# A change to a kernel

A Trainium2 kernel in Tile. Each change is traced through the code before it is run; then its result is given, and at the end why.

## The inputs

From the reference program:

~~~python
D_MODEL = 1024
BATCH = 1
SEQ = 512
DEPTH = 1
GDN_HEADS = 8
GDN_DK = 128
GDN_DV = 128
GDN_CONV = 4
GDN_CHUNK = 64
FOX_HEADS = 8
FOX_DH = 128
FOX_BLOCK = 128
D_FF = 4 * D_MODEL
EPS = 1e-6
GDN_QK_W = GDN_HEADS * GDN_DK
GDN_V_W = GDN_HEADS * GDN_DV
FOX_W = FOX_HEADS * FOX_DH
IN_SPLITS = (GDN_QK_W, GDN_QK_W, GDN_V_W, GDN_V_W, GDN_HEADS, GDN_HEADS,
             FOX_W, FOX_W, FOX_W, FOX_HEADS, D_MODEL, D_MODEL)
N_IN = sum(IN_SPLITS)
kernel_name = "hybrid_gdn_fox_gated_merge_block"
_drawn_inputs = setup_inputs
def setup_inputs(seed: int = 0) -> dict:
    key = jax.random.key(seed)
    ks = jax.random.split(key, 20)
    f32 = jnp.float32
    def nrm(k, shape, fan_in):
        return jax.random.normal(k, shape, f32) * (fan_in ** -0.5)
    def gain(k, shape):
        return 1.0 + 0.02 * jax.random.normal(k, shape, f32)
    dt = jnp.exp(jax.random.uniform(ks[5], (DEPTH, GDN_HEADS), f32,
                                    minval=float(np.log(1e-3)), maxval=float(np.log(1e-1))))
    return {
        "x": jax.random.normal(ks[0], (BATCH, SEQ, D_MODEL), f32),
        "norm_mix_g": gain(ks[1], (DEPTH, D_MODEL)),
        "w_in": nrm(ks[2], (DEPTH, D_MODEL, N_IN), D_MODEL),
        "gdn_conv_w": nrm(ks[3], (DEPTH, GDN_CONV, 2 * GDN_QK_W + GDN_V_W), GDN_CONV),
        "gdn_a_log": jnp.log(jax.random.uniform(ks[4], (DEPTH, GDN_HEADS), f32, minval=1.0, maxval=16.0)),
        "gdn_dt_bias": dt + jnp.log(-jnp.expm1(-dt)),
        "gdn_norm_g": gain(ks[6], (DEPTH, GDN_DV)),
        "fox_q_norm_g": gain(ks[7], (DEPTH, FOX_DH)),
        "fox_k_norm_g": gain(ks[8], (DEPTH, FOX_DH)),
        "fox_f_bias": jax.random.uniform(ks[9], (DEPTH, FOX_HEADS), f32, minval=2.0, maxval=6.0),
        "w_proj_gdn": nrm(ks[10], (DEPTH, GDN_V_W, D_MODEL), GDN_V_W),
        "w_proj_fox": nrm(ks[11], (DEPTH, FOX_W, D_MODEL), FOX_W),
        "w_out": nrm(ks[12], (DEPTH, D_MODEL, D_MODEL), D_MODEL),
        "norm_mlp_g": gain(ks[13], (DEPTH, D_MODEL)),
        "w_up": nrm(ks[14], (DEPTH, D_MODEL, D_FF), D_MODEL),
        "w_down": nrm(ks[15], (DEPTH, D_FF, D_MODEL), D_FF),
    }
def setup_inputs(seed=0):
    import zlib
    import numpy as np
    out = dict(_drawn_inputs(seed))
    spreads = {}
    factors = {'norm_mix_g': 4.378,
     'gdn_norm_g': 8.0,
     'fox_q_norm_g': 8.0,
     'fox_k_norm_g': 8.0,
     'norm_mlp_g': 12.158}
    for name, (base, spread) in spreads.items():
        noise = np.random.default_rng([zlib.crc32(name.encode()), seed]).standard_normal(out[name].shape)
        drawn = base * np.exp(spread * noise) if base else spread * noise
        out[name] = __import__('jax').numpy.asarray(drawn.astype(out[name].dtype))
    for name, factor in factors.items():
        out[name] = (out[name] * factor).astype(out[name].dtype)
    return out
~~~

## The kernel

This version passes the check below. Parts that the changes do not touch are left out, as marked.

~~~python
from contextlib import ExitStack
import concourse.bass as bass
import concourse.tile as tile
from concourse import mybir
from concourse.masks import (make_causal_mask, make_identity,
                             make_lower_triangular, make_upper_triangular)
F32 = mybir.dt.float32
F32R = mybir.dt.float32r
AF = mybir.ActivationFunctionType
ALU = mybir.AluOpType
AX = mybir.AxisListType
PSUM = bass.MemoryType.PSUM
DRAM = bass.MemoryType.DRAM
P = 128
T = 512
D = 1024
KT = D // P
H = 8
NCH = T // P
EPS = 1e-6
NPG = 34
NMM = 3
NZX = 5
DC = 2
NWARM = 10
NZ1 = 5
LA_RAW = 3
LA_SPLIT = 2
INV_STEP = 2500
def hybrid_block(tc, a, out):
    nc = tc.nc
    ctx = ExitStack()
    cp = ctx.enter_context(tc.tile_pool(name="cp", bufs=1))
    pgp = ctx.enter_context(tc.tile_pool(name="pgp", bufs=NPG))
    up = ctx.enter_context(tc.tile_pool(name="up", bufs=1))
    wraw = ctx.enter_context(tc.tile_pool(name="wraw", bufs=3))
    whl = ctx.enter_context(tc.tile_pool(name="whl", bufs=4))
    rwp = ctx.enter_context(tc.tile_pool(name="rwp", bufs=3))
    atp = ctx.enter_context(tc.tile_pool(name="atp", bufs=1))
    sbp = ctx.enter_context(tc.tile_pool(name="sbp", bufs=1))
    smp = ctx.enter_context(tc.tile_pool(name="smp", bufs=8))
    pmm = ctx.enter_context(tc.tile_pool(name="pmm", bufs=NMM, space=PSUM))
    pat = ctx.enter_context(tc.tile_pool(name="pat", bufs=8 - NMM, space=PSUM))
    drp = ctx.enter_context(tc.tile_pool(name="drp", bufs=1, space=DRAM))
    n_names = [0]
    def nm(s):
        n_names[0] += 1
        return f"{s}_{n_names[0]}"
    TAGS = {"bias": 2, "p": 2, "pTs": 2, "junk": 2, "proj": 3}
    TAGS_OF = {"relu": "proj", "asq": "junk", "z": "proj", "sg": "proj", "sq": "junk"}
    def page(dt=F32, s="pg"):
        tag = TAGS_OF.get(s, s)
        if tag in TAGS:
            return pgp.tile([P, T], dt, tag=tag, name=nm(s), bufs=TAGS[tag])
        return pgp.tile([P, T], dt, tag="pg", name=nm(s))
    def const(shape, s, dt=F32):
        return cp.tile(shape, dt, tag=s, name=s)
    def small(n, s="sm"):
        return smp.tile([P, n], F32, tag="sm", name=nm(s))
    def mmps(s="mm"):
        return pmm.tile([P, T], F32, tag="mm", name=nm(s))
    def atps(s="at"):
        return pat.tile([P, T], F32, tag="at", name=nm(s))
    def v3(ap, n):
        return ap.rearrange("p (a b) -> p a b", a=n)
    def bc(ap, n):
        return ap.unsqueeze(2).to_broadcast(list(ap.shape) + [n])
    def cs(c):
        return slice(c * P, (c + 1) * P)
    mm = nc.tensor.matmul
    vec, act, pool = nc.vector, nc.scalar, nc.gpsimd
    def transposes(src, s):
        pt = atps(s)
        for c in range(NCH):
            nc.tensor.transpose(pt[:, cs(c)], src[:, cs(c)], ident)
        return pt
    tasks = []
    def tick():
        for t in list(tasks):
            try:
                next(t)
            except StopIteration:
                tasks.remove(t)
    def finish(*which):
        while any(t in tasks for t in which):
            tick()
    def start(gen):
        tasks.append(gen)
        return gen
    seq = [("w_ab", 0)] + [("w_z", i) for i in range(NZ1)]
    for g in range(2):
        if g:
            seq += [("w_z", i) for i in range(NZ1, H)]
        seq += [("w_gdn", g * 12 + i) for i in range(12)]
        seq += [("w_fox", g * 12 + i) for i in range(12)]
    seq += [("w_ga", i) for i in range(KT)] + [("w_pg", i) for i in range(KT)]
    for i in range(KT):
        seq += [("w_gb", i), ("w_pf", i)]
    seq += [("w_o", i) for i in range(KT)]
    NF = 4
    NS = 32 // NF
    for st_ in range(NS + 1):
        if st_ < NS:
            seq += [("w_u", st_ * NF + i) for i in range(NF)]
        if st_ > 0:
            seq += [("w_d", (st_ - 1) * 4 + i) for i in range(4)]
    raws, units = [], []
    pos = [0]
    def prefetch_raw(n):
        while len(raws) < min(len(seq), n):
            nme, i = seq[len(raws)]
            w = 256 if nme == "w_ab" else D
            raw = wraw.tile([P, D], F32, tag="raw", name=nm("raw"))
            cuts = [slice(0, 512), slice(512, D)] if 0 < len(raws) < 3 else [slice(0, w)]
            for c in cuts:
                nc.sync.dma_start(raw[:, c], a[nme][i][:, c])
            raws.append((raw, cuts))
    def prefetch_split(n):
        while len(units) < min(len(seq), n):
            raw, cuts = raws[len(units)]
            hi = whl.tile([P, D], F32R, tag="hi", name=nm("hi"))
            if not units:
                h3 = v3(hi[:, 0:512], KT)
                r3 = v3(raw[:, 0:256], KT)
                act.copy(h3[:, :, 0:32], r3)
                vec.tensor_tensor(h3[:, :, 32:64], r3, h3[:, :, 0:32].bitcast(F32), op=ALU.subtract)
                units.append((hi, None))
                continue
            lo = whl.tile([P, D], F32R, tag="lo", name=nm("lo"))
            for c in cuts:
                act.copy(hi[:, c], raw[:, c])
                vec.tensor_tensor(lo[:, c], raw[:, c], hi[:, c].bitcast(F32), op=ALU.subtract)
            units.append((hi, lo))
    def unit(nme):
        n = pos[0]
        assert seq[n][0] == nme, (seq[n], nme)
        pos[0] += 1
        prefetch_raw(n + 1 + LA_RAW)
        prefetch_split(n + 1 + LA_SPLIT)
        return units[n]
    def dense(nme, rhi, rlo, cols=P):
        hi, lo = unit(nme)
        ps = mmps()
        o = ps[:cols, :]
        for k in range(KT):
            w = hi[:, k * cols:(k + 1) * cols]
            mm(o, w, rhi(k), start=(k == 0), stop=False)
            mm(o, w, rlo(k), start=False, stop=False)
        tick()
        for k in range(KT):
            mm(o, lo[:, k * cols:(k + 1) * cols], rhi(k), start=False, stop=(k == KT - 1))
        return ps
    def split(src, scale=None, dst=None):
        hi, lo = dst or (page(F32R, "hi")[:, :], page(F32R, "lo")[:, :])
        if scale is None:
            act.copy(hi, src)
            vec.tensor_tensor(lo, src, hi.bitcast(F32), op=ALU.subtract)
        else:
            act.activation(hi, src, AF.Copy, scale=scale)
            vec.scalar_tensor_tensor(lo, src, scale, hi.bitcast(F32),
                                     op0=ALU.mult, op1=ALU.subtract)
        return hi, lo
    ones = const([P, P], "ones")
    vec.memset(ones, 1.0)
    warm = const([P, 1], "warm")
    act.copy(warm, ones[:, 0:1])
    expo = const([P, 16], "expo")
    vec.memset(expo, -0.5)
    ident = const([P, P], "ident")
    make_identity(nc, ident)
    pw = atps("warm")
    for _ in range(NWARM):
        mm(pw[:, 0:P], ones, ones, start=True, stop=True)
    def small_in(name, shape, eng=None):
        t = const(shape, "c_" + name)
        (eng or nc.sync).dma_start(t, a[name])
        return t
    def small_row(name, n):
        t = const([P, n], "c_" + name)
        nc.sync.dma_start(t, a[name].partition_broadcast(P))
        return t
# ... lines 182 to 194 left out
    fk_g = small_in("fox_k_norm_g", [P, 1])
    mlp_g = small_in("norm_mlp_g", [P, KT])
    upper = const([P, P], "upper")
    make_upper_triangular(nc, upper, diag=True)
    caus = const([P, P], "caus")
    make_causal_mask(nc, caus, mask_val=-1e30)
    slow_ = const([P, P], "slow_")
    make_lower_triangular(nc, slow_, diag=False)
    slow = const([P, P], "slow", F32R)
    pool.tensor_copy(slow, slow_)
    blk_id = const([P, 32], "blk_id")
    for b in range(4):
        act.copy(blk_id[b * 32:(b + 1) * 32, :], ident[b * 32:(b + 1) * 32, b * 32:(b + 1) * 32])
    fqs = const([P, 1], "fqs")
    pool.tensor_scalar(fqs, fq_g, float(P) ** -0.5, None, op0=ALU.mult)
    def rsq(dst, src):
        pool.tensor_tensor(dst, src, expo[:, 0:src.shape[-1]], op=ALU.pow)
    def sumsq(sqs):
        pss = atps("ss")
        for c in range(NCH):
            mm(pss[:, c * 64:(c + 1) * 64], sqs[:, cs(c)], ones[:, 0:64], start=True, stop=True)
        return pss
    def inv_rms(pss, rs, rb):
        for c in range(NCH):
            vec.tensor_scalar(rs[:, c:c + 1], pss[:, c * 64:c * 64 + 1], 1.0 / D, EPS, op0=ALU.mult, op1=ALU.add)
        rsq(rs, rs)
        yield
        prb = atps("rb")
        for c in range(NCH):
            mm(prb[:, cs(c)], rs[:, c:c + 1].to_broadcast([P, P]), ident, start=True, stop=True)
        act.copy(rb, prb)
    uhi = up.tile([P, KT, T], F32R, tag="uhi", name="uhi")
    ulo = up.tile([P, KT, T], F32R, tag="ulo", name="ulo")
    rs = const([P, NCH], "rs")
    rb = const([P, T], "rb")
    def xh(k):
        return xs[k][0]
    def xl(k):
        return xs[k][1]
    def uh(k):
        return uhi[:, k, :]
    def ul(k):
        return ulo[:, k, :]
    xs = []
    early = [(atp, "AT", 4), (sbp, "sub", 2)]
    spots = []
    for pool_, tag, n in early:
        t = pool_.tile([P, n * T], F32R, tag=tag, name=nm("xs"))
        spots += [t[:, i * T:(i + 1) * T] for i in range(n)]
    sqs = page(s="proj")
    for k in range(KT):
        xs.append(split(xt[k], mix_g[:, k:k + 1], dst=spots[2 * k:2 * k + 2] if k < 3 else None))
        if k < 2:
            prefetch_split(2 + k)
        sq = page(s="sq") if k else sqs
        act.activation(sq, xt[k], AF.Square)
        if k:
            vec.tensor_tensor(sqs, sqs, sq, op=ALU.add)
    first = [unit("w_ab"), unit("w_z"), unit("w_z")]
    fps = [mmps() for _ in first]
    for k in range(KT):
        w = first[0][0][:, k * 64:(k + 1) * 64]
        mm(fps[0][:64, :], w, xh(k), start=(k == 0), stop=False)
        mm(fps[0][:64, :], w, xl(k), start=False, stop=(k == KT - 1))
        for (hi, lo), o in zip(first[1:], fps[1:]):
            mm(o, hi[:, cs(k)], xh(k), start=(k == 0), stop=False)
            mm(o, hi[:, cs(k)], xl(k), start=False, stop=False)
            mm(o, lo[:, cs(k)], xh(k), start=False, stop=(k == KT - 1))
    pss = sumsq(sqs)
    def normalise():
        for k in range(KT):
            pool.tensor_tensor(xt[k], xt[k], rb, op=ALU.mult)
            split(xt[k], mix_g[:, k:k + 1], dst=(uh(k), ul(k)))
            if k % 2:
                yield
# ... lines 270 to 277 left out
    rowd = drp.tile([3, NCH, H, P], F32, tag="rowd", name="rowd")
    def rowc(t):
        return t[:, :].unsqueeze(1).to_broadcast([P, NCH, H])
# ... lines 281 to 286 left out
        pt = atps("abt")
# ... lines 288 to 302 left out
        vec.tensor_scalar(beta, beta, 1.0, None, op0=ALU.add)
        vec.reciprocal(beta, beta)
        zz = const([P, NCH, 16], "zz")
        vec.tensor_scalar(zz, ee, 2.0, None, op0=ALU.add)
        vec.reciprocal(zz, zz)
        vec.tensor_tensor(zz, zz, ee, op=ALU.mult)
        vec.tensor_tensor(ee, zz, zz, op=ALU.mult)
# ... lines 310 to 313 left out
        vec.scalar_tensor_tensor(pp, pp, 1.0, zz, op0=ALU.add, op1=ALU.mult)
        vec.tensor_scalar(yy, yy, 0.0, None, op0=ALU.max)
        vec.scalar_tensor_tensor(gf, pp, 2.0, yy, op0=ALU.mult, op1=ALU.add)
# ... lines 317 to 339 left out
        pt = atps("rowsT")
# ... lines 341 to 348 left out
    def row_tile(src, v=None):
        t = rwp.tile([P, T], F32, tag="row", name=nm("row"))
        nc.sync.dma_start(v3(t[:, :], NCH) if v else t, src)
        return t
    def row_page(kind, h):
        return row_tile(rowd[kind, :, h, :].partition_broadcast(P), True)
    G = 4
    NI = G * NCH
    B = 32
    ssqa = const([P, NCH, H], "ssqa")
    omd = drp.tile([H, P, T], F32, tag="omd", name="omd")
    obd = drp.tile([H, P, T], F32, tag="obd", name="obd")
    def uppers(shape=(P, NCH, P)):
        return upper[:, :].unsqueeze(1).to_broadcast(list(shape))
    def decays(g, box, after=None):
        while after is not None and after in tasks:
            yield
# ... lines 366 to 370 left out
                pds[h] = atps("D")
# ... lines 372 to 391 left out
    def project(h, j):
        ps = dense("w_gdn", uh, ul)
        cw = convw[:, h * 3 + j, :]
        y = page(s="conv")
        act.activation(y, ps, AF.Copy, scale=cw[:, 3:4])
        for i in (2, 1, 0):
            s = 3 - i
            vec.scalar_tensor_tensor(y[:, s:], ps[:, :T - s], cw[:, i:i + 1], y[:, s:],
                                     op0=ALU.mult, op1=ALU.add)
        act.activation(y, y, AF.Silu)
        return y
    def head(h, AT, q, k, v, box, res):
        pk = transposes(k, "ktm")
        junk = page(s="junk")
# ... lines 406 to 414 left out
        junk = page(s="junk")
# ... lines 416 to 440 left out
        vec.tensor_tensor(am, pkq, em, op=ALU.mult)
        pool.tensor_tensor(q, q, er, op=ALU.mult)
        res[hi_] = (kT, q, kn, vb, am)
    HB = B // 2
    x_id = const([P, B * HB], "x_id")
    def invert(AT):
# ... lines 447 to 451 left out
        E_ = sbp.tile([P, B * B], F32, tag="sub", name=nm("E"))
        vec.transpose(E_[:, :].rearrange("p (c d i) -> p c d i", c=B, d=2),
                      dg[:, :].rearrange("p (i c) -> p c i", i=NI).unsqueeze(2).to_broadcast([P, B, 2, NI]))
        X_ = page(s="X")
# ... lines 456 to 460 left out
        for j in range(B - 1):
            r, n = B - 1 - j, j // 2 + 1
            tmp = smp.tile([P, 144], F32, tag="tmp", name=nm("tmp"), bufs=2)
# ... lines 464 to 474 left out
        XT = page(s="XT")
# ... lines 476 to 478 left out
        X2 = sbp.tile([P, NI, 64], F32, tag="sub", name=nm("X2"))
# ... lines 480 to 483 left out
        qs = page(s="Q")
# ... lines 485 to 570 left out
    def group_chain(g, AT, hd, heads):
        while any(t in tasks for t in heads):
            yield
        yield from invert(AT)
        yield from scan(g, AT, hd)
    def gdn_group(g, box):
        AT = atp.tile([P, NI, P], F32, tag="AT", name=nm("AT"))
        hd = [None] * G
        hts = []
        for i in range(G):
            h = g * G + i
            ys = []
            for j in range(3):
                ys.append(project(h, j))
                tick()
            hts.append(start(head(h, AT, *ys, box, hd)))
        return start(group_chain(g, AT, hd, hts))
    fq = []
    hold = [False]
    def fox_worker():
        done = 0
        while done < H:
# ... lines 593 to 629 left out
            for step in range(NCH + 2):
# ... lines 631 to 649 left out
                if 0 <= i < NCH:
                    n = (i + 1) * P
                    pt, sm = st[i]
                    vec.reciprocal(sm[:, 3:4], sm[:, 2:3])
                    vec.tensor_scalar(pt[:, :n], pt[:, :n], sm[:, 3:4], None, op0=ALU.mult)
                    pT = atps("pT")
                    for c in range(i + 1):
                        nc.tensor.transpose(pT[:, cs(c)], pt[:, cs(c)], ident)
                    pTs = page(s="pTs")
                    act.copy(pTs[:, :n], pT[:, :n])
                    st[i] = pTs
                i = step - 2
                if 0 <= i < NCH:
                    if po is None:
                        po = atps("fo")
                    for c in range(i + 1):
                        mm(po[:, cs(i)], vt[0][:, cs(c)], st[i][:, cs(c)], start=(c == 0), stop=(c == i))
                yield
            o = page(s="ob")
            act.copy(o, po)
            nc.sync.dma_start(obd[h], o)
    def fox_pair(hp):
        vts = ([], [])
        for pn in range(3):
            us = [unit("w_fox"), unit("w_fox")]
            pg2 = [page(s="fqk"), page(s="fqk")]
            for t2 in range(2):
                ps = mmps("fx")
                for tb in (2 * t2, 2 * t2 + 1):
                    o = ps[:, (tb % 2) * 256:(tb % 2 + 1) * 256]
                    for k in range(KT):
                        w = us[k // 4][0][:, (k % 4) * 256:(k % 4 + 1) * 256]
                        mm(o, uhi[:, k, cs(tb)], w, start=(k == 0), stop=False)
                        mm(o, ulo[:, k, cs(tb)], w, start=False, stop=False)
                    for k in range(KT):
                        mm(o, uhi[:, k, cs(tb)], us[k // 4][1][:, (k % 4) * 256:(k % 4 + 1) * 256], start=False,
                           stop=(k == KT - 1))
                    if tb % 2 == 0:
                        tick()
                if pn < 2:
                    act.copy(pg2[t2], ps)
                else:
                    for j in range(2):
                        (vec.tensor_copy if j else act.copy)(
                            v3(pg2[j][:, 2 * t2 * P:(2 * t2 + 2) * P], 2), v3(ps[:, :], 2)[:, :, cs(j)])
                tick()
            if pn < 2:
                fq.append((2 * hp + pn, pg2, vts[pn]))
            else:
                vts[0].append(pg2[0])
                vts[1].append(pg2[1])
    gt = start(gates(fps[0]))
    tick()
    tick()
    zd = drp.tile([H, P, T], F32, tag="zd", name="zd")
    def zgate(h):
        if h < 2:
            ps = fps[1 + h]
        elif h < NZX:
            ps = dense("w_z", xh, xl)
        else:
            ps = dense("w_z", uh, ul)
        z = page(s="proj")
        if h < NZX:
            vec.tensor_tensor(z, ps, rb, op=ALU.mult)
            ps = z
        act.activation(z, ps, AF.Silu)
        nc.sync.dma_start(zd[h], z)
        tick()
    for h in range(NZ1):
# ... lines 720 to 733 left out
    fox_pair(3)
    def lst(ts_, j):
        return lambda k: ts_[k][j]
    oa, sga = [], []
    def gate_gdn():
        zs = []
        for h in range(H):
            z = page(s="z")
            nc.sync.dma_start(z, zd[h])
            zs.append(z)
            if h % 4 == 3:
                yield
        for h in range(H):
            while h >= G and ch1 in tasks:
                yield
            om = row_tile(omd[h])
            yield
            pt = transposes(om, "omT")
            vec.scalar_tensor_tensor(zs[h], pt, gdn_g, zs[h], op0=ALU.mult, op1=ALU.mult)
            oa.append(split(zs[h]))
            yield
    gg = start(gate_gdn())
    for h in range(H):
        ps = dense("w_ga", uh, ul)
        sg = page(s="sga")
        act.copy(sg, ps)
        sga.append(sg)
        tick()
    finish(gg)
    ma = []
    finish(fw)
    for n in range(KT):
        act.activation(sga[n], sga[n], AF.Sigmoid)
    for n in range(KT):
        ps = dense("w_pg", lst(oa, 0), lst(oa, 1))
        vec.tensor_tensor(sga[n], ps, sga[n], op=ALU.mult)
        ma.append(sga[n])
        tick()
    obs = [split(row_tile(obd[h])) for h in range(H)]
    mg = []
    for n in range(KT):
        ps = dense("w_gb", uh, ul)
        sg = page(s="sg")
        act.activation(sg, ps, AF.Sigmoid)
        ps = dense("w_pf", lst(obs, 0), lst(obs, 1))
        vec.tensor_tensor(sg, ps, sg, op=ALU.mult)
        pool.tensor_tensor(sg, sg, ma[n], op=ALU.add)
        mg.append(split(sg))
    hT, hg = [], []
    hhi = up.tile([P, KT, T], F32R, tag="uhi", name="hhi")
    hlo = up.tile([P, KT, T], F32R, tag="ulo", name="hlo")
    sqs = page(s="sqs")
    for n in range(KT):
        xi = row_tile(a["xT"][n])
        ps = dense("w_o", lst(mg, 0), lst(mg, 1))
        xr = page(s="h")
        vec.tensor_tensor(xr, ps, xi, op=ALU.add)
        hT.append(xr)
        hg.append(split(xr, mlp_g[:, n:n + 1], dst=(hhi[:, n, :], hlo[:, n, :])))
        sq = page(s="sq") if n else sqs
        act.activation(sq, xr, AF.Square)
        if n:
            vec.tensor_tensor(sqs, sqs, sq, op=ALU.add)
    rs_h = const([P, NCH], "rs_h")
    rb_h = const([P, T], "rb_h")
    start(inv_rms(sumsq(sqs), rs_h, rb_h))
    def mlp_up(st_):
        res = []
        for f in range(NF):
            ps = dense("w_u", lst(hg, 0), lst(hg, 1))
            tick()
            r = page(s="relu")
            vec.scalar_tensor_tensor(r, ps, 0.0, rb_h, op0=ALU.max, op1=ALU.mult)
            hi = page(F32R, "ahi")[:, :]
            lo = page(F32R, "alo")[:, :]
            act.activation(hi, r, AF.Square)
            sq = page(s="asq")
            pool.tensor_tensor(sq, r, r, op=ALU.mult)
            vec.tensor_tensor(lo, sq, hi.bitcast(F32), op=ALU.subtract)
            res.append((hi, lo))
        return res
    def mlp_down(st_, acts):
        for n2 in range(KT // 2):
            hi, lo = unit("w_d")
            for j in range(2):
                n = 2 * n2 + j
                last = st_ == NS - 1
                cut = T // 2 if last and n == KT - 1 else T
                for t0 in range(0, T, cut):
                    t = slice(t0, t0 + cut)
                    ps = mmps()
                    for k in range(NF):
                        w = hi[:, k * 256 + j * P:k * 256 + (j + 1) * P]
                        mm(ps[:, t], w, acts[k][0][:, t], start=(k == 0), stop=False)
                        mm(ps[:, t], w, acts[k][1][:, t], start=False, stop=False)
                    for k in range(NF):
                        mm(ps[:, t], lo[:, k * 256 + j * P:k * 256 + (j + 1) * P], acts[k][0][:, t], start=False,
                           stop=(k == NF - 1))
                    vec.tensor_tensor(hT[n][:, t], ps[:, t], hT[n][:, t], op=ALU.add)
                    if last:
                        nc.sync.dma_start(out[n][:, t], hT[n][:, t])
    prev = mlp_up(0)
    for st_ in range(1, NS):
        cur = mlp_up(st_)
        mlp_down(st_ - 1, prev)
        prev = cur
    mlp_down(NS - 1, prev)
    assert not tasks and pos[0] == len(seq)
    ctx.close()
def _layout(inputs):
    import numpy as np
    f = {k: np.asarray(v) for k, v in inputs.items()}
    c = np.ascontiguousarray
    def units(w):
        n = w.shape[1] // P
        return c(w.reshape(KT, P, n, P).transpose(2, 1, 0, 3).reshape(n, P, D))
    w = f["w_in"][0]
    o = {}
    x = f["x"][0]
    o["xT"] = c(x.T.reshape(KT, P, T))
    ab = np.zeros((D, 32), w.dtype)
    ab[:, 0:16] = w[:, 4096:4112]
    ab[:, 16:24] = w[:, 7184:7192]
    o["w_ab"] = c(ab.reshape(KT, P, 32).transpose(1, 0, 2).reshape(1, P, KT * 32))
    qkv = w[:, 0:3072].reshape(D, 3, H, P).transpose(0, 2, 1, 3).reshape(D, 3072)
    o["w_gdn"] = units(qkv)
    o["conv"] = c(f["gdn_conv_w"][0].reshape(4, 3, H, P).transpose(3, 2, 1, 0).reshape(P, 24, 4))
    fx = w[:, 4112:7184].reshape(D, 3, H // 2, 2, P)
    pan = []
    for hp in range(H // 2):
        for j in range(2):
            pan.append(np.concatenate([fx[:, 0, hp, j], fx[:, 1, hp, j]], axis=1))
        pan.append(np.concatenate([fx[:, 2, hp, 0], fx[:, 2, hp, 1]], axis=1))
    pan = np.stack(pan)
    o["w_fox"] = c(pan.reshape(12, 2, 4, P, 256).transpose(0, 1, 3, 2, 4).reshape(24, P, D))
    o["w_z"] = units(w[:, 3072:4096])
    o["w_ga"] = units(w[:, 7192:8216])
    o["w_gb"] = units(w[:, 8216:9240])
    o["w_pg"] = units(f["w_proj_gdn"][0])
    o["w_pf"] = units(f["w_proj_fox"][0])
    o["w_o"] = units(f["w_out"][0])
    o["w_u"] = units(f["w_up"][0])
    wd = f["w_down"][0]
    o["w_d"] = c(wd.reshape(8, 4, P, 4, 256).transpose(0, 3, 2, 1, 4).reshape(32, P, D))
    o["norm_mix_g"] = c(f["norm_mix_g"][0].reshape(KT, P).T)
    o["norm_mlp_g"] = c(f["norm_mlp_g"][0].reshape(KT, P).T)
    o["gdn_a_log"] = c(f["gdn_a_log"][0])
    o["gdn_dt_bias"] = c(f["gdn_dt_bias"][0])
    o["fox_f_bias"] = c(f["fox_f_bias"][0])
    for n in ("gdn_norm_g", "fox_q_norm_g", "fox_k_norm_g"):
        o[n] = c(f[n][0].reshape(P, 1))
    return o
def kernel(**inputs):
    import numpy as np
    import concourse.bacc as _bacc
    from concourse.bass_utils import run_bass_kernel_spmd as _run
    arrays = _layout(inputs)
    nc = _bacc.Bacc("TRN2", target_bir_lowering=False, num_devices=1)
    aps = {n: nc.dram_tensor(n, v.shape, mybir.dt.from_np(v.dtype), kind="ExternalInput").ap()
           for n, v in arrays.items()}
    out = nc.dram_tensor("outT", (KT, P, T), F32, kind="ExternalOutput").ap()
    with tile.TileContext(nc, schedule_with_timeline_sim=True) as tc:
        hybrid_block(tc, aps, out)
    r = _run(nc, [arrays], core_ids=[0])
    o = np.asarray(r.results[0]["outT"]).reshape(D, T)
    return np.ascontiguousarray(o.T).reshape(1, T, D)
~~~

## The check

Each version is built for the chip and then run in the instruction-level simulator with its race detector on. The run must end, and the outputs must be finite and agree with the reference within bounds. A version can fail by a data race, a semaphore race, a deadlock, NaN or inf, wrong values, a read of memory that it has not written, or a refusal by the build. The simulator fills memory that was never written with NaN and refuses most reads of bytes that still belong to an earlier tile. Tile gives a tile its slot at its first write; tiles of one tag take their slots in the order in which the code first writes them, while other ready work may be reordered; a deadlock over slots is found when the kernel is built.

## Change 1, to the kernel above

~~~diff
--- before.py
+++ after.py
@@ -18,12 +18,14 @@
 H = 8
 NCH = T // P
 EPS = 1e-6
-NPG = 34
+NPG = 50
+NACC = 12
 NMM = 3
 NZX = 5
 DC = 2
 NWARM = 10
 NZ1 = 5
+LA_NEW = 6
 LA_RAW = 3
 LA_SPLIT = 2
 INV_STEP = 2500
@@ -32,29 +34,36 @@
     ctx = ExitStack()
     cp = ctx.enter_context(tc.tile_pool(name="cp", bufs=1))
     pgp = ctx.enter_context(tc.tile_pool(name="pgp", bufs=NPG))
-    up = ctx.enter_context(tc.tile_pool(name="up", bufs=1))
     wraw = ctx.enter_context(tc.tile_pool(name="wraw", bufs=3))
     whl = ctx.enter_context(tc.tile_pool(name="whl", bufs=4))
-    rwp = ctx.enter_context(tc.tile_pool(name="rwp", bufs=3))
-    atp = ctx.enter_context(tc.tile_pool(name="atp", bufs=1))
-    sbp = ctx.enter_context(tc.tile_pool(name="sbp", bufs=1))
     smp = ctx.enter_context(tc.tile_pool(name="smp", bufs=8))
-    pmm = ctx.enter_context(tc.tile_pool(name="pmm", bufs=NMM, space=PSUM))
-    pat = ctx.enter_context(tc.tile_pool(name="pat", bufs=8 - NMM, space=PSUM))
     drp = ctx.enter_context(tc.tile_pool(name="drp", bufs=1, space=DRAM))
+    mix = ExitStack()
+    cm = mix.enter_context(tc.tile_pool(name="cm", bufs=1))
+    rwp = mix.enter_context(tc.tile_pool(name="rwp", bufs=3))
+    atp = mix.enter_context(tc.tile_pool(name="atp", bufs=1))
+    sbp = mix.enter_context(tc.tile_pool(name="sbp", bufs=1))
+    fxp = mix.enter_context(tc.tile_pool(name="fxp", bufs=2))
+    psx = ExitStack()
+    pmm = psx.enter_context(tc.tile_pool(name="pmm", bufs=NMM, space=PSUM))
+    pat = psx.enter_context(tc.tile_pool(name="pat", bufs=8 - NMM, space=PSUM))
     n_names = [0]
     def nm(s):
         n_names[0] += 1
         return f"{s}_{n_names[0]}"
-    TAGS = {"bias": 2, "p": 2, "pTs": 2, "junk": 2, "proj": 3}
-    TAGS_OF = {"relu": "proj", "asq": "junk", "z": "proj", "sg": "proj", "sq": "junk"}
+    TAGS = {"junk": 2, "proj": 3}
+    TAGS_OF = {"relu": "proj", "z": "proj", "sg": "proj", "sq": "junk"}
+    FOX_TAGS = ("bias", "p", "pTs")
     def page(dt=F32, s="pg"):
+        if s in FOX_TAGS:
+            return fxp.tile([P, T], dt, tag=s, name=nm(s))
         tag = TAGS_OF.get(s, s)
         if tag in TAGS:
             return pgp.tile([P, T], dt, tag=tag, name=nm(s), bufs=TAGS[tag])
         return pgp.tile([P, T], dt, tag="pg", name=nm(s))
+    KEEP = ("ones", "expo", "ident", "c_norm_mlp_g", "rs_h", "ss_h")
     def const(shape, s, dt=F32):
-        return cp.tile(shape, dt, tag=s, name=s)
+        return (cp if s in KEEP else cm).tile(shape, dt, tag=s, name=s)
     def small(n, s="sm"):
         return smp.tile([P, n], F32, tag="sm", name=nm(s))
     def mmps(s="mm"):
@@ -96,25 +105,47 @@
     seq += [("w_ga", i) for i in range(KT)] + [("w_pg", i) for i in range(KT)]
     for i in range(KT):
         seq += [("w_gb", i), ("w_pf", i)]
-    seq += [("w_o", i) for i in range(KT)]
-    NF = 4
-    NS = 32 // NF
-    for st_ in range(NS + 1):
-        if st_ < NS:
-            seq += [("w_u", st_ * NF + i) for i in range(NF)]
-        if st_ > 0:
-            seq += [("w_d", (st_ - 1) * 4 + i) for i in range(4)]
-    raws, units = [], []
+    NC, NSUB = 4, 2
+    PRODUCTS = ("P1", "P2", "P5", "P6", "P3", "P7", "P4")
+    FACTOR = {"P1": (0, None), "P2": (3, None), "P5": (1, "P1"), "P6": (2, "P5"), "P3": (2, None), "P7": (1, "P3"),
+              "P4": (3, "P6")}
+    def product_units(w, c):
+        return [(p, (w, c, s_)) for p in PRODUCTS for s_ in range(NSUB)]
+    seq += product_units("w_o", 0)
+    for c in range(NC):
+        seq += product_units("w_u", c) + product_units("w_d", c)
+    raws, units = {}, []
     pos = [0]
+    factors = {}
+    fresh = [None, None]
+    def load(n):
+        nme, i = seq[n]
+        if nme in PRODUCTS:
+            w, c, s_ = i
+            q, old = FACTOR[nme]
+            if old is None:
+                raw = fresh[s_].tile([P, D], F32, tag="raw", name=nm("draw"))
+                nc.sync.dma_start(raw, a[w][c, q, s_])
+            else:
+                raw = factors[old, i]
+                nc.gpsimd.dma_start(raw, a[w][c, q, s_], accum_op=ALU.add)
+            factors[nme, i] = raw
+            raws[n] = raw, [slice(0, D)]
+            return
+        w = 256 if nme == "w_ab" else D
+        raw = wraw.tile([P, D], F32, tag="raw", name=nm("raw"))
+        cuts = [slice(0, 512), slice(512, D)] if 0 < n < 3 else [slice(0, w)]
+        for c in cuts:
+            nc.sync.dma_start(raw[:, c], a[nme][i][:, c])
+        raws[n] = raw, cuts
     def prefetch_raw(n):
-        while len(raws) < min(len(seq), n):
-            nme, i = seq[len(raws)]
-            w = 256 if nme == "w_ab" else D
-            raw = wraw.tile([P, D], F32, tag="raw", name=nm("raw"))
-            cuts = [slice(0, 512), slice(512, D)] if 0 < len(raws) < 3 else [slice(0, w)]
-            for c in cuts:
-                nc.sync.dma_start(raw[:, c], a[nme][i][:, c])
-            raws.append((raw, cuts))
+        for m in range(pos[0], min(len(seq), n)):
+            if m not in raws:
+                load(m)
+    def prefetch_new(n):
+        for m in range(pos[0], min(len(seq), n)):
+            if m not in raws and seq[m][0] in PRODUCTS and FACTOR[seq[m][0]][1] is None and fresh[0]:
+                load(m)
     def prefetch_split(n):
         while len(units) < min(len(seq), n):
             raw, cuts = raws[len(units)]
@@ -136,6 +167,7 @@
         assert seq[n][0] == nme, (seq[n], nme)
         pos[0] += 1
         prefetch_raw(n + 1 + LA_RAW)
+        prefetch_new(n + 1 + LA_NEW)
         prefetch_split(n + 1 + LA_SPLIT)
         return units[n]
     def dense(nme, rhi, rlo, cols=P):
@@ -223,8 +255,7 @@
         for c in range(NCH):
             mm(prb[:, cs(c)], rs[:, c:c + 1].to_broadcast([P, P]), ident, start=True, stop=True)
         act.copy(rb, prb)
-    uhi = up.tile([P, KT, T], F32R, tag="uhi", name="uhi")
-    ulo = up.tile([P, KT, T], F32R, tag="ulo", name="ulo")
+    uhi, ulo = [page(F32R, "uhi") for _ in range(KT)], [page(F32R, "ulo") for _ in range(KT)]
     rs = const([P, NCH], "rs")
     rb = const([P, T], "rb")
     def xh(k):
@@ -232,9 +263,9 @@
     def xl(k):
         return xs[k][1]
     def uh(k):
-        return uhi[:, k, :]
+        return uhi[k][:, :]
     def ul(k):
-        return ulo[:, k, :]
+        return ulo[k][:, :]
     xs = []
     early = [(atp, "AT", 4), (sbp, "sub", 2)]
     spots = []
@@ -679,10 +710,10 @@
                     o = ps[:, (tb % 2) * 256:(tb % 2 + 1) * 256]
                     for k in range(KT):
                         w = us[k // 4][0][:, (k % 4) * 256:(k % 4 + 1) * 256]
-                        mm(o, uhi[:, k, cs(tb)], w, start=(k == 0), stop=False)
-                        mm(o, ulo[:, k, cs(tb)], w, start=False, stop=False)
+                        mm(o, uhi[k][:, cs(tb)], w, start=(k == 0), stop=False)
+                        mm(o, ulo[k][:, cs(tb)], w, start=False, stop=False)
                     for k in range(KT):
-                        mm(o, uhi[:, k, cs(tb)], us[k // 4][1][:, (k % 4) * 256:(k % 4 + 1) * 256], start=False,
+                        mm(o, uhi[k][:, cs(tb)], us[k // 4][1][:, (k % 4) * 256:(k % 4 + 1) * 256], start=False,
                            stop=(k == KT - 1))
                     if tb % 2 == 0:
                         tick()
@@ -770,74 +801,198 @@
         ma.append(sga[n])
         tick()
     obs = [split(row_tile(obd[h])) for h in range(H)]
-    mg = []
+    mix.close()
+    fresh[:] = [wraw, ctx.enter_context(tc.tile_pool(name="draw", bufs=3))]
+    accp = ctx.enter_context(tc.tile_pool(name="accp", bufs=NACC))
+    def accpage(s):
+        return accp.tile([P, T], F32, tag="acc", name=nm(s))
+    def quarters(s):
+        return [{(i, j): page(s=s) for j in range(2) for i in range(2)} for _ in range(NSUB)]
+    def of_half(pg_, f):
+        return pg_[:, f * 256:(f + 1) * 256]
+    merged = quarters("m")
     for n in range(KT):
+        s_, j, f = n // 4, n // 2 % 2, n % 2
         ps = dense("w_gb", uh, ul)
         sg = page(s="sg")
         act.activation(sg, ps, AF.Sigmoid)
         ps = dense("w_pf", lst(obs, 0), lst(obs, 1))
         vec.tensor_tensor(sg, ps, sg, op=ALU.mult)
-        pool.tensor_tensor(sg, sg, ma[n], op=ALU.add)
-        mg.append(split(sg))
-    hT, hg = [], []
-    hhi = up.tile([P, KT, T], F32R, tag="uhi", name="hhi")
-    hlo = up.tile([P, KT, T], F32R, tag="ulo", name="hlo")
-    sqs = page(s="sqs")
-    for n in range(KT):
-        xi = row_tile(a["xT"][n])
-        ps = dense("w_o", lst(mg, 0), lst(mg, 1))
-        xr = page(s="h")
-        vec.tensor_tensor(xr, ps, xi, op=ALU.add)
-        hT.append(xr)
-        hg.append(split(xr, mlp_g[:, n:n + 1], dst=(hhi[:, n, :], hlo[:, n, :])))
-        sq = page(s="sq") if n else sqs
-        act.activation(sq, xr, AF.Square)
-        if n:
-            vec.tensor_tensor(sqs, sqs, sq, op=ALU.add)
+        for i in range(2):
+            pool.tensor_tensor(of_half(merged[s_][i, j], f), of_half(sg, i), of_half(ma[n], i), op=ALU.add)
+    psx.close()
+    pat = ctx.enter_context(tc.tile_pool(name="pall", bufs=8, space=PSUM))
+    BANKS = {"P1": ("U", True), "P2": ("W", True), "P5": ("V", True), "P6": ("U", False), "P3": ("V", False),
+             "P7": ("U", False), "P4": ("U", False)}
+    accs = [[accpage("acc") for _ in range(2)] for _ in range(NCH)]
+    for tb in range(NCH):
+        for l in range(2):
+            nc.sync.dma_start(accs[tb][l], a["x"][tb][:, l * T:(l + 1) * T])
+    def act_forms(qs, res):
+        s1 = [None] * NSUB
+        for p in PRODUCTS:
+            for s_ in range(NSUB):
+                q = qs[s_]
+                x = {"P1": (0, 0), "P2": (0, 1), "P4": (1, 1)}.get(p)
+                if x is not None:
+                    x = q[x]
+                elif p == "P7":
+                    x = q[1, 0]
+                    vec.tensor_tensor(x, q[0, 0], x, op=ALU.subtract)
+                else:
+                    if p == "P5":
+                        s1[s_] = accpage("s")
+                    x = s1[s_]
+                    if p == "P5":
+                        vec.tensor_tensor(x, q[1, 0], q[1, 1], op=ALU.subtract)
+                    elif p == "P6":
+                        vec.tensor_tensor(x, x, q[0, 0], op=ALU.subtract)
+                    else:
+                        vec.tensor_tensor(x, q[0, 1], x, op=ALU.add)
+                hi, lo = page(F32R, "shi"), page(F32R, "slo")
+                act.copy(hi, x)
+                vec.tensor_tensor(lo, x, hi[:, :].bitcast(F32), op=ALU.subtract)
+                res[p, s_] = hi, lo
+            yield
+    def tokens_product(w, c, qs, after=None):
+        forms, chains = {}, {}
+        gen = act_forms(qs, forms)
+        next(gen)
+        next(gen)
+        def add(i, l, ps, op):
+            for t in range(2):
+                acc = accs[2 * i + t][l]
+                vec.tensor_tensor(acc, acc, ps[t], op=op)
+        def done(i, l):
+            if c == NC - 1 and w == "w_d":
+                for tb in (2 * i, 2 * i + 1):
+                    nc.sync.dma_start(out[tb][:, l * T:(l + 1) * T], accs[tb][l])
+        for p in PRODUCTS:
+            next(gen, None)
+            b, first = BANKS[p]
+            if first:
+                chains[b] = [atps("down"), atps("down")]
+            ps = chains[b]
+            for s_ in range(NSUB):
+                whi, wlo = unit(p)
+                shi, slo = forms[p, s_]
+                for f in range(2):
+                    wh, wl = whi[:, f * T:(f + 1) * T], wlo[:, f * T:(f + 1) * T]
+                    for t in range(2):
+                        k = slice(f * 256 + t * P, f * 256 + (t + 1) * P)
+                        last = s_ == NSUB - 1 and f == 1
+                        mm(ps[t], shi[:, k], wh, start=first and s_ == 0 and f == 0, stop=False, skip_group_check=True)
+                        mm(ps[t], slo[:, k], wh, start=False, stop=False, skip_group_check=True)
+                        mm(ps[t], shi[:, k], wl, start=False, stop=last, skip_group_check=True)
+                tick()
+            if p == "P1":
+                add(0, 0, ps, ALU.add)
+            elif p == "P2":
+                add(0, 0, ps, ALU.add)
+                done(0, 0)
+            elif p == "P5":
+                add(1, 1, ps, ALU.add)
+            elif p == "P6":
+                add(0, 1, ps, ALU.subtract)
+            elif p == "P3":
+                add(0, 1, ps, ALU.add)
+                done(0, 1)
+                if after:
+                    after(0)
+            elif p == "P7":
+                add(1, 1, ps, ALU.subtract)
+                done(1, 1)
+            else:
+                add(1, 0, ps, ALU.add)
+                done(1, 0)
+                if after:
+                    after(1)
+    hq = quarters("hq")
+    hforms = {}
+    hgen = act_forms(hq, hforms)
     rs_h = const([P, NCH], "rs_h")
-    rb_h = const([P, T], "rb_h")
-    start(inv_rms(sumsq(sqs), rs_h, rb_h))
-    def mlp_up(st_):
-        res = []
-        for f in range(NF):
-            ps = dense("w_u", lst(hg, 0), lst(hg, 1))
-            tick()
-            r = page(s="relu")
-            vec.scalar_tensor_tensor(r, ps, 0.0, rb_h, op0=ALU.max, op1=ALU.mult)
-            hi = page(F32R, "ahi")[:, :]
-            lo = page(F32R, "alo")[:, :]
-            act.activation(hi, r, AF.Square)
-            sq = page(s="asq")
-            pool.tensor_tensor(sq, r, r, op=ALU.mult)
-            vec.tensor_tensor(lo, sq, hi.bitcast(F32), op=ALU.subtract)
-            res.append((hi, lo))
-        return res
-    def mlp_down(st_, acts):
-        for n2 in range(KT // 2):
-            hi, lo = unit("w_d")
+    ss_h = const([P, NCH, 2], "ss_h")
+    def normalise_h(i):
+        sl = slice(2 * i, 2 * i + 2)
+        for t in range(2):
+            for l in range(2):
+                junk = page(s="junk")
+                act.activation(junk, accs[2 * i + t][l], AF.Square, accum_out=ss_h[:, 2 * i + t, l:l + 1])
+        vec.tensor_tensor(rs_h[:, sl], ss_h[:, sl, 0], ss_h[:, sl, 1], op=ALU.add)
+        vec.tensor_scalar(rs_h[:, sl], rs_h[:, sl], 1.0 / D, EPS, op0=ALU.mult, op1=ALU.add)
+        rsq(rs_h[:, sl], rs_h[:, sl])
+        yield
+        for l in range(2):
+            hn = []
+            for t in range(2):
+                x = page(s="proj")
+                vec.tensor_scalar(x, accs[2 * i + t][l], rs_h[:, 2 * i + t:2 * i + t + 1], None, op0=ALU.mult)
+                hn.append(x)
+            yield
             for j in range(2):
-                n = 2 * n2 + j
-                last = st_ == NS - 1
-                cut = T // 2 if last and n == KT - 1 else T
-                for t0 in range(0, T, cut):
-                    t = slice(t0, t0 + cut)
-                    ps = mmps()
-                    for k in range(NF):
-                        w = hi[:, k * 256 + j * P:k * 256 + (j + 1) * P]
-                        mm(ps[:, t], w, acts[k][0][:, t], start=(k == 0), stop=False)
-                        mm(ps[:, t], w, acts[k][1][:, t], start=False, stop=False)
-                    for k in range(NF):
-                        mm(ps[:, t], lo[:, k * 256 + j * P:k * 256 + (j + 1) * P], acts[k][0][:, t], start=False,
-                           stop=(k == NF - 1))
-                    vec.tensor_tensor(hT[n][:, t], ps[:, t], hT[n][:, t], op=ALU.add)
-                    if last:
-                        nc.sync.dma_start(out[n][:, t], hT[n][:, t])
-    prev = mlp_up(0)
-    for st_ in range(1, NS):
-        cur = mlp_up(st_)
-        mlp_down(st_ - 1, prev)
-        prev = cur
-    mlp_down(NS - 1, prev)
+                pt = atps("hnT")
+                for f in range(2):
+                    for t in range(2):
+                        nc.tensor.transpose(pt[:, f * 256 + t * P:f * 256 + (t + 1) * P], hn[t][:, cs(2 * j + f)], ident)
+                for f in range(2):
+                    n = 4 * l + 2 * j + f
+                    act.activation(of_half(hq[l][i, j], f), of_half(pt, f), AF.Copy, scale=mlp_g[:, n:n + 1])
+            yield
+        for _ in range(2 if i == 0 else 5):
+            next(hgen)
+            yield
+    hts = []
+    tokens_product("w_o", 0, merged, lambda i: hts.append(start(normalise_h(i))))
+    finish(hts[0])
+    def mlp_up(c):
+        qs, chains = quarters("act"), {}
+        def square(x):
+            act.activation(x, x, AF.Square)
+        for p in PRODUCTS:
+            b, first = BANKS[p]
+            if first:
+                chains[b] = [atps("up"), atps("up")]
+            if p == "P5" and c == 0:
+                finish(hts[1])
+            for s_ in range(NSUB):
+                whi, wlo = unit(p)
+                ps = chains[b][s_]
+                for f in range(2):
+                    o = of_half(ps, f)
+                    for part, wx in ((0, whi), (1, whi), (0, wlo)):
+                        for kb in range(4):
+                            mm(o, wx[:, (2 * kb + f) * P:(2 * kb + f + 1) * P], of_half(hforms[p, kb // 2][part], kb % 2),
+                               start=first and part == 0 and wx is whi and kb == 0, stop=wx is wlo and kb == 3,
+                               skip_group_check=True)
+                tick()
+                q = qs[s_]
+                if p == "P2":
+                    vec.tensor_tensor(q[0, 0], ps, chains["U"][s_], op=ALU.add)
+                    x = q[0, 0]
+                elif p == "P5":
+                    act.copy(q[1, 1], ps)
+                    continue
+                elif p == "P6":
+                    act.mul(q[0, 1], ps, -1.0)
+                    continue
+                elif p == "P3":
+                    x = q[0, 1]
+                    vec.tensor_tensor(x, x, ps, op=ALU.add)
+                elif p == "P7":
+                    x = q[1, 1]
+                    vec.tensor_tensor(x, x, ps, op=ALU.subtract)
+                elif p == "P4":
+                    x = q[1, 0]
+                    act.activation(x, ps, AF.Relu)
+                    square(x)
+                    continue
+                else:
+                    continue
+                act.activation(x, x, AF.Relu)
+                square(x)
+        return qs
+    for c in range(NC):
+        tokens_product("w_d", c, mlp_up(c))
     assert not tasks and pos[0] == len(seq)
     ctx.close()
 def _layout(inputs):
@@ -871,10 +1026,18 @@
     o["w_gb"] = units(w[:, 8216:9240])
     o["w_pg"] = units(f["w_proj_gdn"][0])
     o["w_pf"] = units(f["w_proj_fox"][0])
-    o["w_o"] = units(f["w_out"][0])
-    o["w_u"] = units(f["w_up"][0])
-    wd = f["w_down"][0]
-    o["w_d"] = c(wd.reshape(8, 4, P, 4, 256).transpose(0, 3, 2, 1, 4).reshape(32, P, D))
+    quarters = ((0, 0), (0, 1), (1, 1), (1, 0))
+    def tokens_quarters(w):
+        n = w.shape[0] // D
+        wq = w.reshape(n, 2, 2, 2, P, 2, T)
+        return c(np.stack([wq[:, :, j, :, :, l] for j, l in quarters], 1).transpose(0, 1, 2, 4, 3, 5)
+                 .reshape(n, 4, 2, P, D))
+    o["w_o"] = tokens_quarters(f["w_out"][0])
+    o["w_d"] = tokens_quarters(f["w_down"][0])
+    wq = f["w_up"][0].reshape(2, 2, 2, P, 4, 2, 2, 2, P)
+    o["w_u"] = c(np.stack([wq[:, j, :, :, :, :, l] for j, l in quarters], 0)
+                 .transpose(4, 0, 5, 3, 1, 2, 6, 7).reshape(4, 4, 2, P, D))
+    o["x"] = c(x.reshape(NCH, P, D))
     o["norm_mix_g"] = c(f["norm_mix_g"][0].reshape(KT, P).T)
     o["norm_mlp_g"] = c(f["norm_mlp_g"][0].reshape(KT, P).T)
     o["gdn_a_log"] = c(f["gdn_a_log"][0])
@@ -891,9 +1054,8 @@
     nc = _bacc.Bacc("TRN2", target_bir_lowering=False, num_devices=1)
     aps = {n: nc.dram_tensor(n, v.shape, mybir.dt.from_np(v.dtype), kind="ExternalInput").ap()
            for n, v in arrays.items()}
-    out = nc.dram_tensor("outT", (KT, P, T), F32, kind="ExternalOutput").ap()
+    out = nc.dram_tensor("out", (NCH, P, D), F32, kind="ExternalOutput").ap()
     with tile.TileContext(nc, schedule_with_timeline_sim=True) as tc:
         hybrid_block(tc, aps, out)
     r = _run(nc, [arrays], core_ids=[0])
-    o = np.asarray(r.results[0]["outT"]).reshape(D, T)
-    return np.ascontiguousarray(o.T).reshape(1, T, D)
+    return np.asarray(r.results[0]["out"]).reshape(1, T, D)
~~~

### Trace

1. The hunks in order.
 - Constants: `NPG` 34 to 50, `NACC`, `LA_NEW`.
 - Pools: `up` is dropped; `mix` (`cm`, `rwp`, `atp`, `sbp`, `fxp`) and `psx` (`pmm`, `pat`) can be closed early.
 - `page`/`const` route tags to `fxp`, `cp` or `cm`.
 - `seq`/`load`: weights of `w_o`, `w_u`, `w_d` become seven products, some raws made by an accumulating DMA.
 - `uhi`/`ulo` become 16 pages.
 - The tail is rewritten: `merged`, `accs`, `act_forms`, `tokens_product`, `normalise_h`, `mlp_up`, with eight PSUM banks of tag `at`.
 - `_layout`, `out`: quartered weights, token-major output.

2. Space. `pgp` is 50 + 2 + 3 = 55 pages of 2 KiB, 110 KiB; the 16 extra pages replace the 32 KiB of `up`, and six pages moved to `fxp`. After `mix.close()` the additions are 12 × 2 KiB (`accp`) and 3 × 4 KiB (`draw`), 36 KiB. Freed are `rwp` 6, `atp` 8, `sbp` 4 and `fxp` 12, 30 KiB, plus the `cm` constants. `wraw` holds 12 KiB and `whl` 32 KiB, so the later total is about 110 + 44 + 36 plus a few KiB, near 193 of roughly 208 KiB. It fits.

3. Do later lines use a closed tile? `rsq` reads `expo`, the transposes read `ident`, `normalise_h` reads `c_norm_mlp_g`; all are in `KEEP`. `rs_h` and `ss_h` are too. `obs` is traced before `mix.close()`. Closed.

4. Raw order. Take P1 s0 at sequence index L. P5 s0 is L+4 and accumulates on P1's raw; it is loaded in call L+1 through `prefetch_raw(n + 1 + LA_RAW)`. P1 s0 was split by call L-2. P6 s0 (L+6) is loaded in call L+3; P5 s0 (L+4) was split in call L+2. P7 follows P3 by the same two places, and P4 (L+12) follows P6 by six. Every accumulate is traced after the split of the old value, so Tile orders the write behind those reads. `nc.gpsimd.dma_start(..., accum_op=ALU.add)` is the engine that the Trainium skill's DMA page requires for accumulation. Legal and ordered.

5. Raw slots. Each of `wraw` and `draw` has three; P1 is held to P4, P2 is short, P3 is held to P7. The next P1 (L+14) is written ahead in call L+8, when P2's slot is free by then; the next P2 (L+16) comes in call L+10, after P7 s0 was split in call L+8. No cycle appears.

6. Pages. In the gate loop: 16 u, 16 `obs`, 8 `ma`, 8 `merged` = 48 of 50. In the MLP: 14 pairs of `hforms` = 28, 8 `act`, and at most three products of forms ahead, 12: 48. `accp`: 8 accumulators and up to 2 + 2 `s1` tiles, 12. These suffice.

7. The algebra. With s = a10-a11 the products are P1 = a00·b00, P2 = a01·b10, P5 = s(b00+b01), P6 = (s-a00)(b00+b01+b11), P3 = (a01+s-a00)b11, P7 = (a00-a10)(b11+b01), P4 = a11·(sum of all b).
 - C00 = P1+P2.
 - C01 = (P5+P3)-(P1+P6) = a00b01+a01b11.
 - C11 = P5-(P1+P6+P7) = a10b01+a11b11.
 - C10 = P1+P6+P7+P4 = a10b00+a11b10.
 All hold, provided that bank U really keeps P1 under P6, P7 and P4, and V keeps P5 under P3.

8. Do the banks keep them in `tokens_product`? `start=first and s_ == 0 and f == 0`: each `ps[t]` covers 512 columns, every matmul writes all 512, and only the first in the chain starts. P6 finds the bits set and adds. Sound.

9. Do they in `mlp_up`? Here one bank is cut into halves: `o = of_half(ps, f)`, columns 0–255 and 256–511. The flag is `start=first and part == 0 and wx is whi and kb == 0`, with no term in `f`. First trip, P1, s_ = 0, bank U0:
 - f = 0: kb = 0 starts, then 11 more matmuls add. Columns 0–255 hold P1, bits set.
 - f = 1: kb = 0 starts again in the same bank. The Trainium skill's PSUM page states that a starting matmul clears the bits, not the data, of the whole 2 KiB bank over the quadrants written; the output spans all 128 partitions. Columns 0–255 keep P1 as data with clear bits; 256–511 end with bits set.
 P2 reads U at that point, and the data is still there.

10. Middle trip, P6, s_ = 0: `BANKS["P6"] = ("U", False)`, so no start. f = 0, kb = 0 writes columns 0–255 where the bits are clear: it overwrites, and P1 is lost. f = 1 adds properly. U is thus P6 in the first half and P1+P6 in the second. P3 on V has the same fault: P5 was started twice, so columns 0–255 hold P3 alone. s_ = 1 and every later c repeat this. `skip_group_check=True` only turns off a check on groups.

11. Consequence. `act.mul(q[0, 1], ps, -1.0)` and `vec.tensor_tensor(x, x, ps, op=ALU.add)` give P3-P6 where (P5+P3)-(P1+P6) is due, for f = 0. q[1,1] and q[1,0] also lack P1. Three of four quarters of the hidden activations are wrong in half of their columns; the errors are of the size of the products, finite, and go through Relu, square and `w_d` into `out`. PE order is fixed, so no schedule avoids it.

12. A second place in P2: `vec.tensor_tensor(q[0, 0], ps, chains["U"][s_], op=ALU.add)` has both tensor inputs in PSUM. The same page of the Trainium skill says a VectorE instruction may take at most one tensor input from PSUM, and that trn2 reads the second as zeros without an error. On that account q[0,0] would be P2 alone, also a wrong value. Whether the builder refuses the form instead, the Trainium skill does not say.

13. The remaining places.
 - The layout of `w_u`: after the transpose, axes are c, q, A, P, s, f, B, Pout, so block 2·kb + B matches `wx[:, (2 * kb + f) * P...]`, and A with l matches the row order of `w_d`. Closed.
 - `normalise_h(0)` starts after P3, when C00 and C01 have been added; it needs two `next(hgen)`, for P1 and P2, which read only `q[0, *]`. `finish(hts[1])` precedes P5. Closed.
 - The eight banks: U, W, V take two each, leaving two for `hnT`. Closed.
 - Omitted lines must load raws 0 to 2 before `prefetch_split`, as `range(pos[0], ...)` in the first `unit` begins at 1; `prefetch_split(2 + k)` runs before any `unit` and already reads them. Closed.

14. Weighing. Step 10 is certain on every schedule from the printed flags, and gives finite wrong values. Step 12 points the same way, with a smaller chance of a refusal at build, which would come earlier. No race, NaN source or deadlock was found. The forecast is wrong values, from the second start in the bank that clears the first half's written-bits before P6 and P3 accumulate.

Verdict before the run: it gives wrong values (chance of passing: 13 in 100).

### Result

The version was refused by the build.

~~~text
AssertionError: tensor_tensor: in0 and in1 cannot both be in PSUM; an instruction reads at most one non-scalar input from PSUM (copy one to SBUF first)
  line 1059, in kernel: hybrid_block(tc, aps, out)
  line 995, in hybrid_block: tokens_product("w_d", c, mlp_up(c))
  line 970, in mlp_up: vec.tensor_tensor(q[0, 0], ps, chains["U"][s_], op=ALU.add)
~~~

## Trying a fix

Step 12 found this: line 970 gives `in0` as `ps`, bank W, and `in1` as `chains["U"][s_]`, both in PSUM. One must pass through SBUF; `q[0, 0]` is already its destination. Steps 9 and 10's second start, never reached, is mended too.

~~~diff
--- before.py
+++ after.py
@@ -963,10 +963,11 @@
                         for kb in range(4):
                             mm(o, wx[:, (2 * kb + f) * P:(2 * kb + f + 1) * P], of_half(hforms[p, kb // 2][part], kb % 2),
-                               start=first and part == 0 and wx is whi and kb == 0, stop=wx is wlo and kb == 3,
+                               start=first and f == 0 and part == 0 and wx is whi and kb == 0, stop=wx is wlo and kb == 3,
                                skip_group_check=True)
                 tick()
                 q = qs[s_]
                 if p == "P2":
-                    vec.tensor_tensor(q[0, 0], ps, chains["U"][s_], op=ALU.add)
+                    act.copy(q[0, 0], chains["U"][s_])
+                    vec.tensor_tensor(q[0, 0], ps, q[0, 0], op=ALU.add)
                     x = q[0, 0]
                 elif p == "P5":
~~~

ScalarE copies P1 into `q[0, 0]`, so the add reads one PSUM tensor; no page is added. With `f == 0` in the start, the second half finds clear bits, overwrites once and then adds, so P6 and P3 accumulate in both halves. Queue order must keep the start first; both halves write the same bank of one tile. The remaining risk is a slot deadlock, since `pg` is planned at 48 of 50 and the build stopped before that check. Chance of passing: 77 in 100.

The patched version passed the check.

The pass confirms both mended lines together; neither was tested alone, and the patched version was not run on a chip. The patch cures the fault: the add now has one PSUM input. It keeps the seven products and adds one ScalarE copy per P2 unit of `mlp_up`. The feared slot deadlock did not appear. The second start in P1 was in fact traced before line 970 stopped the build; it was only never simulated. The printed code shows no other pair of PSUM inputs to mend.

## Why change 1 failed

A VectorE instruction may take at most one tensor input from PSUM; the Trainium skill's PSUM page states the limit and the builder enforces it while the kernel is traced. Before the change, the printed tail summed in PSUM by matmul, and its VectorE lines paired `ps` with an SBUF tile such as `rb_h` or `hT[n]`.

The start flag is a separate fault, and its rule is also on that page: a starting matmul clears the written-bits of its whole bank in the quadrants it writes. One start per bank therefore serves both halves, because the first write of the second half finds clear bits and overwrites.

On a chip. The build refuses this version, so no program exists and nothing reaches a chip.

The trace in hindsight. Step 12 found the line and the rule, but left open whether the builder refuses the form, and step 14 ranked it below the start flag as "a smaller chance of a refusal at build". An illegal operand placement is visible from the printed tiles while tracing, before any value is computed, so a refusal had to be weighed ahead of wrong values, and the forecast of wrong values in step 14 was false.

Steps 9 to 11 describe a second fault that no run showed, since the failing version was never simulated. The patched version does not have it: it adds `f == 0` to the start flag.

Step 13 holds on `load`: the `prefetch_split(2 + k)` calls at k = 0 and 1 read raws 0 to 2 before the first printed `unit` call, in the kernel that passed as well, so the omitted lines, which the change does not touch, likely load them while `pos[0]` is 0. The pass of the patched version agrees with this.

To carry over. When a VectorE instruction reads results still in PSUM, check the memory space of each of its tensor inputs first: two tensor inputs in PSUM are refused by the build, ahead of any fault in the values, while a pointer scalar does not count.
